# A change to a kernel

A Trainium2 kernel in raw Bass. Each change is traced through the code before it is run; then its result is given, and at the end why.

## The inputs

From the reference program:

~~~python
D_MODEL = 1024
BATCH = 1
SEQ = 512
DEPTH = 1
N_META = 16
GRID_W = 64
Q_BLOCK = 128
HEAD_DIM = 64
ROPE_THETA = 10000.0
EPS = 1e-6
A_HEADS = 8
A_KV_HEADS = 2
A_GROUP = A_HEADS // A_KV_HEADS
A_WIDTH = A_HEADS * HEAD_DIM
A_KV_WIDTH = A_KV_HEADS * HEAD_DIM
B_HEADS = 4
B_VDIM = 2 * HEAD_DIM
B_WIDTH = B_HEADS * B_VDIM
MIX_WIDTH = A_WIDTH + B_WIDTH
IN_WIDTH = A_WIDTH + 2 * A_KV_WIDTH + 3 * B_WIDTH
D_FF = -(-8 * D_MODEL // (3 * 256)) * 256
MLA_HEADS = 8
MLA_Q_RANK = 384
MLA_KV_RANK = 256
MLA_NOPE_DIM = 64
MLA_ROPE_DIM = 32
MLA_V_DIM = 64
MLA_QK_DIM = MLA_NOPE_DIM + MLA_ROPE_DIM
FOX_HEADS = 8
FOX_HEAD_DIM = 64
FOX_WIDTH = FOX_HEADS * FOX_HEAD_DIM
MIX_WIDTH_2 = MLA_HEADS * MLA_V_DIM + FOX_WIDTH
BLOCK_Q = 128
IN_SPLITS = (MLA_Q_RANK, MLA_KV_RANK, MLA_ROPE_DIM, FOX_WIDTH, FOX_WIDTH, FOX_WIDTH, FOX_HEADS)
IN_WIDTH_2 = sum(IN_SPLITS)
PEER_HEADS = 8
N_KEYS = 128
N_EXPERTS = N_KEYS * N_KEYS
PEER_QDIM = 256
PEER_HALF = PEER_QDIM // 2
def setup_inputs(seed=0):
    out = dict(first_inputs(seed))
    for name, value in second_inputs(seed + 1).items():
        if name != "x":
            out[name + "_2"] = value
    return out
def setup_inputs(seed=0):
    import zlib
    import numpy as np
    out = dict(_drawn_inputs(seed))
    spreads = {}
    factors = {'a_q_norm_g': 8.0,
     'a_k_norm_g': 8.0,
     'b_lambda_k1': 8.0,
     'b_lambda_q2': 8.0,
     'b_ada_2': 7.54,
     'norm1_g_2': 8.0,
     'mla_qa_g_2': 8.0,
     'mla_kva_g_2': 8.0,
     'w_uq_2': 2.899,
     'mla_q_g_2': 8.0,
     'mla_k_g_2': 8.0,
     'fox_q_g_2': 8.0,
     'fox_k_g_2': 8.0,
     'norm2_g_2': 8.0}
    for name, (base, spread) in spreads.items():
        noise = np.random.default_rng([zlib.crc32(name.encode()), seed]).standard_normal(out[name].shape)
        drawn = base * np.exp(spread * noise) if base else spread * noise
        out[name] = __import__('jax').numpy.asarray(drawn.astype(out[name].dtype))
    for name, factor in factors.items():
        out[name] = (out[name] * factor).astype(out[name].dtype)
    return out
~~~

## The kernel

This version passes the check below. Parts that the changes do not touch are left out, as marked.

~~~python
from contextlib import ExitStack
import numpy as np
import concourse.bass as bass
from concourse import mybir
ALU = mybir.AluOpType
ACT = mybir.ActivationFunctionType
F32 = mybir.dt.float32
F32R = mybir.dt.float32r
BF16 = mybir.dt.bfloat16
I32 = mybir.dt.int32
U32 = mybir.dt.uint32
AX = mybir.AxisListType
P = 128
D = 1024
KD = D // P
T = 4
META = 16
KEYS = T * P + META
HALF = KEYS // 2
FF = 2816
NF = FF // P
EPS = 1e-6
HD = 64
SCALE = HD ** -0.5
# ... lines 25 to 30 left out
PH, TOPK, NKEYS = 8, 16, 128
# ... lines 32 to 41 left out
HT = P // 2
CHUNK = 4
# ... lines 44 to 49 left out
CH = 2048
W_IN, W_OUT = 0, 9
W_GU = W_OUT + 4
W_DOWN = W_GU + NF
W_IN2 = W_DOWN + NF // 2
W_LAT = W_IN2 + 9
W_O2 = W_LAT + 3
W_PQ = W_O2 + 4
NCHUNK = W_PQ + 8
WR = 6
# ... lines 60 to 69 left out
def build(nc, wst, wada, x_in, meta_in, cols_in, rowsa_in, rowsb_in, rope_in, const_in, pos_in,
          subk_in, peer_u, peer_v, out):
    ctx = ExitStack()
    with ctx:
# ... lines 74 to 77 left out
        def cut(arena, at, *dims):
            n = int(np.prod(dims))
            v = arena[:, at:at + n]
            if len(dims) == 2:
                return v.rearrange("p (a b) -> p a b", a=dims[0])
            if len(dims) == 3:
                return v.rearrange("p (a b c) -> p a b c", a=dims[0], b=dims[1])
            return v
        def over(ap, n):
            return ap.unsqueeze(len(ap.shape)).broadcast_to([*ap.shape, n])
        def each(ap, n):
            return ap.unsqueeze(1).broadcast_to([ap.shape[0], n, *ap.shape[1:]])
        ps = ctx.enter_context(nc.psum_tensor("ps", [P, 8, 512], F32))
        x = sb("x", [P, T, D])
        big_at = -(-nc.sbuf_base // 32) * 32
        big = sb("big", [P, WR * CH + 4224])
        r2 = sb("r2", [P, 17312])
# ... lines 95 to 100 stand in the diff
        rowsa = sb("rowsa", [P, NRA - 512])
        rowsb = sb("rowsb", [P, NRB - D])
        mod = sb("mod", [P, 48])
        gs = sb("gs", [P, 2, KD])
        lnst = sb("lnst", [P, 3, 20])
# ... lines 106 to 115 left out
        ring = cut(big, 0, WR, CH)
        hT = cut(big, WR * CH, KD, KEYS)
        qz = cut(r1, 0, 16, 512)
        kTa = cut(r1, 8192, 2, KEYS)
        kTb = cut(r1, 8192 + 2 * KEYS, 4, KEYS)
        va = cut(r2, 0, T + 1, 128)
        vb = cut(r2, 640, T + 1, 512)
        rope = cut(r2, 3200, 8, 5, HD)
        sqb = cut(r2, 5760, 2, 256)
        raw = cut(r2, 6272, 3, 256)
        xr = cut(r2, 7040, 256)
        ra = cut(r2, 7296, 256)
        rb = cut(r2, 7552, 256)
# ... lines 129 to 137 stand in the diff
        sqo = cut(r2, 16768, 512)
        sst = sb("sst", [P, 4, 64])
        ost = sb("ost", [P, 3, 16])
        coef = sb("coef", [P, 32])
        aT = cut(r1, 0, NF, 512)
        sg = cut(r2, 7168, 2, 512)
        xn1 = cut(r1, 4096, 2, D)
        adar = cut(r2, 0, 4, D)
        crow = cut(r2, 4096, D)
        ctmp = cut(r2, 5120, D)
        gbc = cut(r2, 6144, KD, P)
        def halves(name, byte, n):
            return nc.alloc_sbuf_tensor_at(name, [P, n], F32R, offset=byte)
        w_hi_f = halves("w_hi", r2_at + 4 * 8192, 2 * CH)
# ... lines 152 to 157 stand in the diff
        a_lo_f = halves("a_lo", big_at + 4 * (WR * CH + 2 * D), 2 * D)
        a_hi, a_lo = cut(a_hi_f, 0, 2, 2, 512), cut(a_lo_f, 0, 2, 2, 512)
        h2_lo_f = halves("h2_lo", r2_at, KD * 512)
        w2_hi_f = halves("w2_hi", big_at + 4 * (WR * CH + 4224 + 17312), 2 * CH)
        h2_lo, w2_hi = cut(h2_lo_f, 0, KD, 512), cut(w2_hi_f, 0, 2, CH)
        o2_hi = cut(h2_lo_f, 0, 2, CH)
        w3_hi = cut(halves("w3_hi", big_at + 4 * (WR * CH + 4224 + 17312 + 4096), CH), 0, CH)
        h2_full = cut(r2, 0, KD, 512)
        w_hi, w_lo = cut(w_hi_f, 0, 2, CH), cut(w_lo_f, 0, WR, CH)
        h_hi, h_lo = cut(h_hi_f, 0, KD, KEYS), cut(h_lo_f, 0, KD, 512)
        h_full = cut(r2, 13216, KD, 512)
        kT_mla = cut(r1, 0, 8, 512)
        kT_fox = cut(r1, 4096, 8, 512)
        v_fox = cut(r1, 8192, T, 512)
# ... lines 172 to 175 left out
        qktok = [[cut(r2, at, 8, MLA_QK), cut(r2, at + 768, 8, MLA_QK)] for at in (12960, 14496)]
# ... lines 177 to 181 left out
        latn = cut(big, WR * CH, 640)
        latT = cut(big, WR * CH + 640, 2, 5 * P)
        msq = cut(big, WR * CH + 1920, 2, 8, MLA_QK)
        rp = cut(big, WR * CH + 3456, 4, 8, 16)
        pair_r = cut(halves("pair_r", big_at + 4 * (WR * CH + 3968), 2 * P), 0, 2, P)
        prob2 = cut(big, WR * CH, 4, 512)
        probT2 = cut(big, WR * CH + 2048, 2, 512)
        trig = cut(r1, 10240, 5, T * 16)
        fst = cut(r1, 10560, 3, 16, 4)
        mst = cut(r1, 10752, 3, T, 16)
        logf = cut(r1, 10944, 3, 32)
        fcum = cut(r1, 11040, 2, T, 8)
        lst = cut(r1, 11104, 3, 8)
        sst2 = sst
        qpT = cut(r1, 0, 4, 512)
        subk = cut(r1, 2048, 16, P)
# ... lines 198 to 201 left out
        gtmp = cut(r1, 10240, 2, 256)
        keys = cut(r1, 10720, NKEYS)
        r1_at = big_at + 4 * (WR * CH + 4224 + 17312)
        hd_hi = cut(halves("hd_hi", r1_at + 4 * 4096, KD * DN), 0, KD, DN)
        hd_lo = cut(halves("hd_lo", r1_at + 4 * (4096 + KD * DN), KD * DN), 0, KD, DN)
        uraw = cut(r2, 9216, UR, D)
        uT_hi = cut(halves("uT_hi", r2_at + 4 * (9216 + UR * D), D), 0, 2, KD // 2, P)
        uT_lo = cut(halves("uT_lo", r2_at + 4 * (10240 + UR * D), D), 0, 2, KD // 2, P)
# ... lines 210 to 221 left out
        one = [[cut(r1, CHUNK * P * (2 * b + a), CHUNK, P) for a in range(2)] for b in range(4)]
        slotT = [gates[:, 0, 0:384], gates[:, 0, 384:768], r1[:, 10240:10624]]
        xback = [cut(big, 8192 + D * i, D) for i in range(T)]
        hot = cut(nc.alloc_sbuf_tensor_at("hot", [P, TOPK * SLOTS], BF16, offset=r2_at), 0, TOPK, SLOTS)
        ranks_of = cut(nc.alloc_sbuf_tensor_at("ranks_of", [P, TOPK * SLOTS], BF16, offset=r2_at + 4 * 1024), 0, TOPK, SLOTS)
# ... lines 227 to 231 left out
        picks = [v.rearrange("p (a s) -> p a s", a=2) for v in (gates[:, 0, 768:1024], r1[:, 10848:11104], rowsb[:, 0:256])]
        gring = cut(big, 0, 2, 2 * DT, GB * HT)
        w_of = cut(big, 4096, 2, DN)
        ew_lo = cut(halves("ew_lo", big_at + 4 * 4096, 2 * DN), 0, 2, DN)
        ew_hi = cut(halves("ew_hi", big_at + 4 * (4096 + 2 * DN), 2 * DN), 0, 2, DN)
        v_hi = cut(halves("v_hi", big_at + 4 * 5632, 2 * D), 0, 2, D)
        vraw = cut(r1, 0, VR, D)
        v_lo = cut(halves("v_lo", r1_at, VR * D), 0, VR, D)
# ... lines 240 to 242 left out
        minus = halves("minus", big_at + 4 * (WR * CH + 4096), P)[:]
        hot3 = cut(r1, 3072, TOPK, 16)
        ranks3 = cut(r1, 3328, 2, TOPK)
        bits3 = cut(r1, 3360, 2, TOPK).bitcast(U32)
        topf3 = cut(r1, 3392, 2, TOPK)
        wrap3 = cut(r1, 3424, TOPK)
        e3 = cut(r1, 3440, 2, TOPK)
        expf = cut(r1, 3472, TOPK)
        idx = cut(r1, 3488, SLOTS).bitcast(U32)
        dots = cut(r1, 3616, SLOTS)
        wts = cut(r1, 3744, SLOTS)
# ... lines 254 to 260 left out
        w_used = sem("w_used")
        setup_pool, setup_dve = sem("setup_pool"), sem("setup_dve")
        ln_rms, ln_xn, ln_tr, ln_hT = sem("ln_rms"), sem("ln_xn"), sem("ln_tr"), sem("ln_hT")
        pj_acc, pj_raw, pj_red, pj_rms, pj_tok, pj_tr, pj_ev = (
            sem(n) for n in ("pj_acc", "pj_raw", "pj_red", "pj_rms", "pj_tok", "pj_tr", "pj_ev"))
# ... lines 266 to 275 left out
        w_hi_done, w_lo_done = sem("w_hi_done"), sem("w_lo_done")
        mixt_lo = sem("mixt_lo")
        a_hi_done, a_lo_done = sem("a_hi_done"), sem("a_lo_done")
# ... lines 279 to 310 left out
        in2_jobs = [(n, t) for t in range(T) for n in range(2)] + [(n, t) for n in range(2, 9) for t in range(T)]
        units2 = [(t, (h + 8 * (t == 0)) % HEADS2) for t in range(T) for h in range(HEADS2)]
        pj_jobs = [(n, t) for n in range(9) for t in range(T + (n in (2, 5, 6, 7, 8)))]
        QK = sum(n < 7 for n, _ in pj_jobs)
        ln_base = [0, 5, 9, 13]
# ... lines 316 to 321 stand in the diff
                return w3_hi
            if c < W_LAT:
# ... lines 324 to 330 stand in the diff
        gate_at = (NF - 5, NF - 3)
        def rows_of(t):
            return P if t < T else META
        pv_jobs = []
        for t in range(T):
# ... lines 336 to 339 left out
        pv_of = {s + j: i for i, (t, s, n, h) in enumerate(pv_jobs) for j in range(n)}
# ... lines 341 to 368 left out
        def halves_after(n):
            extra = sum(LOOKUPS.values())
            done = []
            for m in (n, n + 1):
                t, c = m // NCH, m % NCH
                past = m + extra * min(t, DT - 1) + sum(w for at, w in LOOKUPS.items() if at < c and t < DT - 1)
# ... lines 375 to 378 left out
        def _(sp):
            for t in range(T):
                sp.dma_start(x[:, t, :], x_in[t]).then_inc(x_in_s[t], 16)
            for c in range(WR):
                sp.dma_start(ring[:, c, :], wst[c]).then_inc(w_load[c], 16)
            whole = (NCHUNK - WR) // WR
            with sp.Fori(0, whole) as i:
                for c in range(WR):
                    sp.wait_ge(w_used, i * WR + (c + 1))
                    sp.dma_start(ring[:, c, :], wst[bass.ds(i * WR + (WR + c), 1), :, :].rearrange("a p n -> p (a n)")
                                 ).then_inc(w_load[c], 16)
            for c in range(WR * (whole + 1), NCHUNK):
                sp.wait_ge(w_used, c - WR + 1)
                sp.dma_start(ring[:, c % WR, :], wst[c]).then_inc(w_load[c % WR], 16)
# ... lines 393 to 443 left out
                    sp.dma_start(out[t][:, 512 * half:512 * half + 512], xback[t][:, 512 * half:512 * half + 512]).then_inc(y_out, 16)
            sp.wait_ge(y_out, 16 * (2 * DT + 1))
        @block.gpsimd
        def _(pool):
# ... lines 448 to 455 stand in the diff
                pool.tensor_copy(high_of(c), ring[:, c % WR, :]).then_inc(w_hi_done, 1)
                pool.wait_ge(w_hi_done, split_no(c))
                pool.tensor_tensor(w_lo[:, c % WR, :], ring[:, c % WR, :], high_of(c).bitcast(F32),
                                   ALU.subtract).then_inc(w_lo_done, 1)
            pool.wait_ge(exp_done, 32)
            split(W_OUT)
            split(W_OUT + 1)
            pool.wait_ge(exp_done, 16 * (T - 1) + 8)
            split(W_OUT + 2)
            split(W_OUT + 3)
# ... lines 466 to 474 left out
            pool.wait_ge(ln_tr, 13)
            pool.memset(ftok, 0.0)
            pool.drain()
            pool.memset(ftok[:, 0:2, :, HD:HD + 1], SCALE)
            pool.memset(ftok[:, 2:4, :, HD + 1:HD + 2], 1.0)
            pool.drain().then_inc(setup_pool, 1)
            pool.wait_ge(exp2, HEADS2 * (T - 1) + 8)
            split(W_O2)
            split(W_O2 + 1)
            pool.wait_ge(w_used, W_PQ)
# ... lines 485 to 501 left out
        def _(act):
            act.dma_start(const[:], const_in).then_inc(const_in_s, 16)
            act.dma_start(cols[:], cols_in).then_inc(const_in_s, 16)
            act.dma_start(xmeta[0:META, :], meta_in).then_inc(x_in_s[4], 16)
            act.dma_start(ropec, rope_in).then_inc(rope_in_s, 16)
            act.dma_start(ropeg, rowsa_in[:, 0:512].broadcast_to([P, 512])).then_inc(rope_in_s, 16)
# ... lines 508 to 510 left out
            def norm(layer, tiles, junk):
                for t in tiles:
                    o, n = ln_base[layer] + t, rows_of(t)
                    if layer == 0:
                        act.wait_ge(x_in_s[t], 16)
                        if t == 0:
                            act.wait_ge(setup_dve, 1)
                    elif layer == 2:
                        act.wait_ge(down_add, 2 * (t + 1))
                    else:
                        act.wait_ge(out_add, 16 * (layer // 3) + 4 * (t + 1))
                    if t >= 2:
                        act.wait_ge(ln_tr, o - 1)
                    src = xmeta[0:n, :] if t == T else x[:, t, :]
                    act.activation(junk[0:n, t % 2, :], src, ACT.Square, scale=1 / 32, bias=zero[0:n, :],
                                   accum_out=lnst[0:n, 0, o:o + 1])
# ... lines 527 to 533 stand in the diff
                act.wait_ge(pj_red, j + 1)
                act.activation(qst[0:r, j % 4, 1, :], qst[0:r, j % 4, 0, :], ACT.Sqrt,
                               bias=eps[0:r, :]).then_inc(pj_rms, 1)
            def pj_evac(j):
                n, t = pj_jobs[j]
                r, s = rows_of(t), t * P
                act.wait_ge(pj_tr, j + 1)
                if j == 0:
                    act.wait_ge(setup_pool, 1)
                b = ps[:, j % 4, 0:256].rearrange("p (c n) -> p c n", c=2)
                if n in (0, 1, 3, 4):
                    h = 4 * n if n < 2 else 8 + 4 * (n - 3)
                    act.activation(qz[0:64, h:h + 4:2, s:s + P], b[0:64], ACT.Copy)
                    act.activation(qz[64:P, h + 1:h + 4:2, s:s + P], b[64:P], ACT.Copy).then_inc(pj_ev, 1)
                elif n == 2:
                    act.activation(kTa[:, :, s:s + r], b[:, :, 0:r], ACT.Copy).then_inc(pj_ev, 1)
                else:
                    act.activation(kTb[:, 2 * (n - 5):2 * (n - 5) + 2, s:s + r], b[:, :, 0:r],
# ... lines 552 to 558 stand in the diff
                    if j >= 2:
                        act.wait_ge(pj_red, j - 1)
                    if j >= 3:
                        act.wait_ge(pj_tok, j - 2)
                    act.activation(sqb[0:r, j % 2, 0:w], b[:, 0:w], ACT.Square, scale=1 / 8, bias=zero[0:r, :])
                    if n == 2:
                        act.activation(va[0:r, t, :], b[:, P:256], ACT.Copy)
                    act.activation(raw[0:r, j % 3, 0:w], b[:, 0:w], ACT.Copy)
                else:
                    act.activation(vb[0:r, t, (n - 7) * 256:(n - 6) * 256], b, ACT.Copy)
                act.drain().then_inc(pj_raw, 1)
                if 1 <= j <= QK:
                    pj_sqrt(j - 1)
                if 3 <= j < QK + 3:
# ... lines 573 to 586 stand in the diff
                    act.wait_ge(pt_ready, pv_of[s - 4] + 1)
                act.activation(prob[:, s % 4, 0:KEYS].rearrange("p (a b) -> p a b", a=2),
                               ps[:, 2 * (s % 2):2 * (s % 2) + 2, 0:HALF], ACT.Exp,
                               bias=sst[:, 1, s:s + 1], accum_out=sst[:, 2, s:s + 1])
                act.drain().then_inc(exp_done, 1)
            def prob_evac(p):
# ... lines 593 to 595 left out
                act.activation(probT[:, p % 2, 0:512], ps[:, 4 + p % 2, :], ACT.Copy).then_inc(pta_done, 1)
# ... lines 597 to 603 left out
            def sub_root(lo, hi):
                act.activation(ost[:, 1, 4 * lo:4 * hi], ost[:, 0, 4 * lo:4 * hi], ACT.Sqrt,
# ... lines 606 to 618 left out
            def mix_and_norm(first, layer, junk):
                for t in range(T + 1):
                    if t < T:
                        act.wait_ge(mixt_tr, first + t + 1)
                        act.activation(h_hi[:, :, t * P:(t + 1) * P],
                                       ps[:, 0:2, :].rearrange("p a (b n) -> p (a b) n", n=P),
                                       ACT.Copy).then_inc(mixt_ev, 1)
                    if t == T - 1 and not first:
                        high_part(W_GU)
                    if t == 0 and first:
                        act.wait_ge(w_lo_done, split_no(W_O2 + 1))
                        high_part(W_O2 + 2)
                        high_part(W_O2 + 3)
                    if t:
                        norm(layer, [t - 1], junk)
            mix_and_norm(0, 1, xn1)
            def high_act(g):
                if g >= 2:
                    act.wait_ge(w_used, W_DOWN + g - 1)
                act.activation(a_hi[:, g % 2], aT[:, 2 * g:2 * g + 2, :], ACT.Copy).then_inc(a_hi_done, 1)
            high_part(W_GU + 1)
            act.wait_ge(crow_in_s, 16)
            act.activation(ctmp, crow, ACT.Exp, scale=-1.0, bias=zero[:]).then_inc(once_act, 1)
            for f in range(NF):
# ... lines 643 to 648 left out
                high_part(W_GU + f + 2)
                for g in range(2):
                    if f == gate_at[g] + 1:
                        act.wait_ge(gate_acc, g + 1)
                        act.activation(gates[:, g, :].rearrange("p (a b) -> p a b", a=2),
                                       ps[:, 4 + 2 * g:6 + 2 * g, :], ACT.Copy).then_inc(gate_ev, 1)
            high_act(1)
            for g in range(2, NF // 2):
                high_part(W_DOWN + g)
                high_act(g)
            for c in range(3):
                high_part(W_IN2 + c)
            norm(2, range(T), xn)
# ... lines 662 to 664 left out
            def fx_evac(k):
                n, t = 3 + k // T, k % T
                dst = qT_fox if n < 5 else kT_fox
                h = 4 * ((n - 3) % 2)
                act.wait_ge(fx_tr, k + 1)
                act.activation(dst[:, h:h + 4, t * P:(t + 1) * P],
                               ps[:, k % 4, :].rearrange("p (a n) -> p a n", a=4), ACT.Copy).then_inc(fx_ev, 1)
            def latent_squares(t):
                for i, (at, n) in enumerate(((0, QR), (QR, KVR))):
                    act.drain()
                    act.activation(lat_junk[:, 0:n], lat[:, t, at:at + n], ACT.Square, scale=n ** -0.5, bias=zero[:],
# ... lines 676 to 679 left out
            for j in range(9 * T):
# ... lines 681 to 683 left out
                if t == 0 and 2 <= n < 8:
                    high_part(W_IN2 + n + 1)
                b = ps[:, 4 + j % 4, 0:256]
                if n < 3:
                    first = 256 * ((n + 2) % 3)
                    w = min(256, LAT - first)
                    act.activation(lat[:, t, first:first + w], b[:, 0:w], ACT.Copy)
                elif n < 7:
# ... lines 692 to 696 left out
                    act.activation(fraw[:, k % 2, :], b, ACT.Copy)
                else:
                    act.activation(v_fox[:, t, 256 * (n - 7):256 * (n - 6)], b, ACT.Copy)
# ... lines 700 to 715 left out
            act.activation(pair_r[:, 0, :], ident, ACT.Copy)
            act.activation(pair_r[:, 1, :], maskt, ACT.Copy)
            def latent_evac(t):
                for g in range(4):
                    dst = qT_mla if g < 2 else kT_mla
                    act.wait_ge(mq_tr, 4 * t + g + 1)
                    act.activation(dst[0:MLA_QK, 4 * (g % 2):4 * (g % 2) + 4, t * P:(t + 1) * P],
                                   ps[0:MLA_QK, 6 + g % 2, :].rearrange("p (a n) -> p a n", a=4),
                                   ACT.Copy).then_inc(mq_ev, 1)
# ... lines 725 to 733 left out
            for t in range(T):
# ... lines 735 to 741 left out
                act.activation(qtok, ps[:, 2:4, 0:384].rearrange("p a (b n) -> p a b n", n=MLA_QK), ACT.Copy).then_inc(la_free, 1)
# ... lines 743 to 745 left out
                act.activation(v_mla[:, t, :].rearrange("p (h n) -> p h n", h=8), kv[:, :, 64:P], ACT.Copy).then_inc(la_free, 1)
# ... lines 747 to 761 left out
            for i in range(T * HEADS2 + 1):
                if 2 <= i < T * HEADS2:
                    exp_unit(i)
                if i >= 1:
# ... lines 766 to 770 left out
                    act.activation(probT2[:, u % 2, 0:n], ps[:, 2 + u % 2, 0:n], ACT.Copy).then_inc(pt2_done, 1)
            mix_and_norm(T, 3, xn4)
            act.wait_ge(h2_tr, 1)
            act.activation(h2.rearrange("p (a b) -> p a b", a=2), ps[:, 4:6, :], ACT.Copy).then_inc(h2_ev, 1)
            def u_high(s):
# ... lines 776 to 778 left out
                act.activation(uT_hi[:, s % 2], ps[:, in_bank(s), :].rearrange("p (k n) -> p k n", k=KD // 2), ACT.Copy
                               ).then_inc(u_hi_done, 1)
            def v_high(i):
# ... lines 782 to 784 left out
                act.activation(v_hi[:, i % 2, :], vraw[:, i % VR, :], ACT.Copy).then_inc(v_hi_done, 1)
            def w_high(i):
# ... lines 787 to 789 left out
                act.activation(ew_hi[:, i % 2, :], w_of[:, i % 2, :], ACT.Copy).then_inc(ew_hi_done, 1)
# ... lines 791 to 796 left out
            def u_rest(s):
# ... lines 798 to 800 left out
                act.activation(uT_lo[:, s % 2], ps[:, in_bank(s), :].rearrange("p (k n) -> p k n", k=KD // 2), ACT.Copy
                               ).then_inc(u_lo_done, 1)
            for c in range(17):
                if c < 16:
# ... lines 805 to 807 left out
                    act.activation(qpT[:, c % 4, :], ps[:, c % 4, :], ACT.Copy).then_inc(qp_ev, 1)
                if c >= 1:
                    act.wait_ge(sk_acc, c)
                    act.activation(scf[:, :, (c - 1) * P:c * P],
                                   ps[:, 4 + (c - 1) % 4, :].rearrange("p (t n) -> p t n", t=T),
                                   ACT.Copy).then_inc(sk_ev, 1)
            def slots_evac(t):
                act.wait_ge(slot_tr, t + 1)
                act.activation(slotT[t], ps[:, 2, 0:384], ACT.Copy).then_inc(slot_ready, 1)
# ... lines 817 to 827 left out
            act.activation(minus, ident, ACT.Copy, scale=-1.0).then_inc(minus_ready, 1)
# ... lines 829 to 841 left out
            for t in range(DT):
                for c in range(NCH):
                    n = t * NCH + c
                    h, at = n * CHUNK // HT, n * CHUNK % HT
                    if at == 0:
                        stage_free(act, h)
                    act.wait_ge(g_acc, n + 1)
                    act.activation(stage[h % 2][:, :, at:at + CHUNK],
                                   ps[:, 5 + n % 3, :].rearrange("p (t e) -> p e t", t=CHUNK), ACT.Copy).then_inc(g_ev, 1)
# ... lines 851 to 885 left out
        def _(v):
            v.memset(zero[:], 0.0)
            v.memset(eps[:], EPS)
            v.drain().then_inc(setup_dve, 1)
            def norm(layer, tiles, buf):
                tiles = list(tiles)
                def scaled(t):
                    o, n = ln_base[layer] + t, rows_of(t)
                    v.wait_ge(ln_rms, o + 1)
                    v.reciprocal(lnst[0:n, 2, o:o + 1], lnst[0:n, 1, o:o + 1])
                    v.drain()
                    src = xmeta[0:n, :] if t == T else x[:, t, :]
                    v.tensor_scalar(buf[0:n, t % 2, :], src, lnst[0:n, 2, o:o + 1], None, ALU.mult).then_inc(ln_xn, 1)
                def evac(t):
                    o, n = ln_base[layer] + t, rows_of(t)
                    v.wait_ge(ln_tr, o + 1)
                    b = 2 if layer in (1, 3) else 2 * (t % 2)
# ... lines 903 to 910 stand in the diff
                        v.tensor_tensor(dst, src, over(g, n), ALU.mult)
                        v.drain()
# ... lines 913 to 919 stand in the diff
                        v.tensor_tensor(full, full, over(mod[:, 0:KD], n), ALU.add)
                        v.drain()
                    v.tensor_copy(high, full)
                    v.drain()
                    v.tensor_tensor(low, full, high.bitcast(F32), ALU.subtract).then_inc(ln_hT, 1)
                return scaled, evac
            def norm_all(layer, tiles, buf):
                scaled, evac = norm(layer, tiles, buf)
                for t in tiles:
                    scaled(t)
                    if t:
# ... lines 931 to 944 stand in the diff
                v.wait_ge(pj_raw, j + 1)
                v.tensor_reduce(qst[0:r, j % 4, 0, 0:hh],
                                sqb[0:r, j % 2, 0:64 * hh].rearrange("p (h d) -> p h d", h=hh), AX.X, ALU.add)
                if hh == 2:
                    v.memset(qst[0:r, j % 4, 0, 2:4], 1.0)
                v.drain().then_inc(pj_red, 1)
            def pj_rope(j):
                n, t = pj_jobs[j]
                r, hh = rows_of(t), 2 if n == 2 else 4
# ... lines 954 to 958 left out
                src = raw[0:r, j % 3, 0:w].rearrange("p (h d) -> p h d", h=hh)
                a = xr[0:r, 0:w].rearrange("p (h d) -> p h d", h=hh)
                v.tensor_tensor(a, src, over(qst[0:r, j % 4, 2, 0:hh], HD), ALU.mult)
# ... lines 962 to 972 left out
                if n == 2:
                    dst = tok[0:r, j % 3, :].rearrange("p (h two d) -> p h two d", h=2, two=2)
                    rb3 = rb[0:r, 0:w].rearrange("p (h d) -> p h d", h=hh)
                    v.tensor_tensor(dst[:, :, 0, :], straight, rb3, ALU.add)
                    v.tensor_tensor(dst[:, :, 1, :], straight, rb3, ALU.add)
# ... lines 978 to 993 left out
            v.tensor_tensor(neglam[:, 0:1], neglam[:, 3:4], neglam[:, 2:3], ALU.subtract)
            v.drain()
            v.tensor_scalar(neglam[:, 1:2], neglam[:, 0:1], LAM_INIT, None, ALU.subtract)
            v.drain()
            def low_part(c):
                v.wait_ge(w_hi_done, split_no(c))
                v.tensor_tensor(w_lo[:, c % WR, :], ring[:, c % WR, :], high_of(c).bitcast(F32),
                                ALU.subtract).then_inc(w_lo_done, 1)
            def mixed_low(first, t, low):
                v.wait_ge(mixt_ev, first + t + 1)
                at = slice(t * P, (t + 1) * P)
                v.tensor_tensor(low[:, :, at], ps[:, 0:2, :].rearrange("p a (b n) -> p (a b) n", n=P),
                                h_hi[:, :, at].bitcast(F32), ALU.subtract).then_inc(mixt_lo, 1)
# ... lines 1007 to 1028 left out
            def head_out(i):
# ... lines 1030 to 1036 left out
                else:
                    at = 512 + P * h
                    v.tensor_scalar(mixed[:, t, at:at + P], ps[:, 6 + i % 2, o:o + P], sst[:, 3, s:s + 1], None,
                                    ALU.mult).then_inc(o_done, 1)
            def sub_norm(t):
# ... lines 1042 to 1045 left out
                v.tensor_tensor(o, o, over(ost[:, 2, 4 * t:4 * t + 4], P), ALU.mult)
# ... lines 1047 to 1063 left out
            mixed_low(0, 0, h_lo)
            sub_norm(2)
            sub_norm(T - 1)
            def low_act(g):
                v.wait_ge(a_hi_done, g + 1)
                v.tensor_tensor(a_lo[:, g % 2], aT[:, 2 * g:2 * g + 2, :], a_hi[:, g % 2].bitcast(F32),
                                ALU.subtract).then_inc(a_lo_done, 1)
            scaled, evac = norm(1, range(T), xn1)
            for t in range(T):
                if t + 1 < T:
                    mixed_low(0, t + 1, h_lo)
                else:
                    low_part(W_GU)
# ... lines 1077 to 1097 left out
            for f in range(NF):
# ... lines 1099 to 1108 left out
                for g in range(2):
                    if f == gate_at[g] - 1:
# ... lines 1111 to 1115 left out
                        v.tensor_copy(gbc, over(mod[:, 24 * g + 16:24 * g + 24], P)).then_inc(gbc_ready, 1)
# ... lines 1117 to 1147 left out
            v.tensor_tensor(logf[:, 2, :], logf[:, 2, :], logf[:, 1, :], ALU.subtract).then_inc(once_dve, 1)
# ... lines 1149 to 1154 left out
            for q, quarter in ((2, 0.25), (3, 0.0)):
# ... lines 1156 to 1162 left out
                src = ang
                for part in (PI2_A, PI2_B, PI2_C):
                    v.scalar_tensor_tensor(out=red, in0=turn, scalar=-part, in1=src, op0=ALU.mult, op1=ALU.add)
                    v.drain()
                    src = red
# ... lines 1168 to 1179 left out
            v.wait_ge(setup_pool, 3)
            for k in range(17):
# ... lines 1182 to 1188 left out
                if k >= 1:
# ... lines 1190 to 1196 left out
                    src = fraw[:, q % 2, :].rearrange("p (h d) -> p h d", h=4)
# ... lines 1198 to 1205 left out
                    at = HD if isk else HD + 1
# ... lines 1207 to 1220 left out
            def latent_turn(t):
# ... lines 1222 to 1224 left out
                dst = latT[:, t % 2, :].rearrange("p (a n) -> p a n", a=5)
# ... lines 1226 to 1234 left out
            for t in range(T):
# ... lines 1236 to 1254 left out
                for i, buf in bufs:
                    lo, hi = buf[:, :, 64:80], buf[:, :, 80:96]
# ... lines 1257 to 1299 left out
            for t in range(DT):
                full = hT[:, :, t * P:t * P + P]
                v.tensor_copy(hd_hi[:, :, t * P:t * P + P], full)
                v.drain()
                v.tensor_tensor(hd_lo[:, :, t * P:t * P + P], full, hd_hi[:, :, t * P:t * P + P].bitcast(F32),
                                ALU.subtract).then_inc(hd_ready, 1)
# ... lines 1306 to 1381 left out
            def u_low(s):
                v.wait_ge(u_hi_done, s + 1)
                v.tensor_tensor(uT_lo[:, s % 2], ps[:, in_bank(s), :].rearrange("p (k n) -> p k n", k=KD // 2),
                                uT_hi[:, s % 2].bitcast(F32), ALU.subtract).then_inc(u_lo_done, 1)
            def v_low(i):
                v.wait_ge(v_hi_done, i + 1)
                v.tensor_tensor(v_lo[:, i % VR, :], vraw[:, i % VR, :], v_hi[:, i % 2, :].bitcast(F32),
                                ALU.subtract).then_inc(v_lo_done, 1)
# ... lines 1390 to 1398 left out
            def w_low(i):
                v.wait_ge(ew_hi_done, i + 1)
                v.tensor_tensor(ew_lo[:, i % 2, :], w_of[:, i % 2, :], ew_hi[:, i % 2, :].bitcast(F32),
                                ALU.subtract).then_inc(ew_lo_done, 1)
# ... lines 1403 to 1417 left out
            for t in range(DT):
                v.wait_ge(slot_ready, t + 1)
                for c in range(NCH):
# ... lines 1421 to 1425 left out
                    for k in range(CHUNK):
                        at = CHUNK * c + k
                        mk = v.tensor_scalar(one[n % 4][1][:, k, :], keys, slotT[t][:, P + at:P + at + 1],
                                             slotT[t][:, 2 * P + at:2 * P + at + 1], ALU.is_equal, ALU.mult)
# ... lines 1430 to 1436 left out
            def picks3(h, a):
# ... lines 1438 to 1441 left out
                v.tensor_tensor(hot3, over(ranks3[:, a, :], TOPK), each(iota, TOPK), ALU.is_equal)
# ... lines 1443 to 1465 left out
            def weights3(h):
                at = slice(TOPK * h, TOPK * h + TOPK)
                s = DT * PH + h
                v.wait_ge(gate3, h + 1)
                v.tensor_reduce(gst[:, 0, s:s + 1], gate[:, DT, at], AX.X, ALU.add)
# ... lines 1471 to 1474 left out
                v.scalar_tensor_tensor(out=wts[:, at], in0=dots[:, at], scalar=gst[:, 1, s:s + 1], in1=gate[:, DT, at],
# ... lines 1476 to 1496 left out
            def finish3(part):
# ... lines 1498 to 1500 left out
                elif part == 1:
                    v.tensor_tensor(yacc[:, 0, :], yacc[:, 0, :], gates[:, 1, :], ALU.mult)
# ... lines 1503 to 1509 left out
            for i in range(NE):
# ... lines 1511 to 1525 left out
                for h, part in tops_at(i):
# ... lines 1527 to 1529 left out
                    elif part == 2:
# ... lines 1531 to 1536 left out
            for t in range(DT):
                for half in range(2):
                    v.wait_ge(v_acc, NE + 2 * t + half)
                    y = ps[:, 2 + 2 * t + half, :]
                    v.tensor_tensor(y, y, gates[:, 1, 512 * half:512 * half + 512], ALU.mult)
# ... lines 1542 to 1545 left out
        def _(pe):
            pe.wait_ge(const_in_s, 32)
            def norm(layer, tiles, buf):
                for t in tiles:
                    o, n = ln_base[layer] + t, rows_of(t)
                    pe.wait_ge(ln_xn, o + 1)
                    if layer in (1, 3):
                        b = 2
                        if t:
                            pe.wait_ge(ln_hT, o)
                    else:
                        b = 2 * (t % 2)
                        if t >= 2:
                            pe.wait_ge(ln_hT, o - 1)
                    for k in range(KD):
# ... lines 1561 to 1589 stand in the diff
                    pj_transposes(j - 3)
            pe.wait_ge(pj_ev, QK)
            pe.wait_ge(pj_raw, len(pj_jobs))
            pe.wait_ge(setup_pool, 2)
            def scores(s):
# ... lines 1595 to 1637 left out
            def linear_high_first(c, t, bank, low, low_ready):
                whi, wlo = [w.rearrange("p (k n) -> p k n", k=KD) for w in (high_of(c), w_lo[:, c % WR, :])]
                at = slice(t * P, (t + 1) * P)
                for k in range(KD):
                    pe.matmul(ps[:, bank, 0:256], h_hi[:, k, at], whi[:, k, :], start=(k == 0), stop=False)
                    pe.matmul(ps[:, bank, 0:256], h_hi[:, k, at], wlo[:, k, :], start=False, stop=False)
                low_ready()
                for k in range(KD):
                    mm = pe.matmul(ps[:, bank, 0:256], low[:, k, at], whi[:, k, :], start=False, stop=(k == KD - 1))
                return mm
            def linear_split(c, t, bank, low):
                w_parts = [w.rearrange("p (k n) -> p k n", k=KD) for w in (high_of(c), w_lo[:, c % WR, :])]
                for k in range(KD):
                    for i, (w, h) in enumerate(passes(w_parts, (h_hi, low))):
                        mm = pe.matmul(ps[:, bank, 0:256], h[:, k, t * P:(t + 1) * P], w[:, k, :],
                                       start=(k == 0 and i == 0), stop=(k == KD - 1 and i == 2))
                return mm
            def mixed_linear(src, first, c0, layer, buf, low, ready):
                def transposes(t):
# ... lines 1657 to 1660 left out
                    for k in range(KD):
                        mm = pe.transpose(ps[:, k // 4, P * (k % 4):P * (k % 4) + P], src[:, t, P * k:P * k + P], ident)
                    mm.then_inc(mixt_tr, 1)
                transposes(0)
                for t in range(T):
# ... lines 1666 to 1669 left out
                    for n in range(4):
                        pe.wait_ge(w_lo_done, split_no(c0 + n))
                        if t:
                            pe.wait_ge(out_add, 4 * (first + t - 1) + n + 1)
                        if t == 0 and n == 0:
                            pe.wait_ge(mixt_ev, first + 1)
                            mm = linear_high_first(c0, 0, 4, low, lambda: pe.wait_ge(mixt_lo, first + 1))
                        else:
                            mm = linear_split(c0 + n, t, 4 + n, low)
# ... lines 1679 to 1681 left out
                        if t == T - 1:
                            pe.drain().then_inc(w_used, 1)
                        if t and n == 1:
                            norm(layer, [t - 1], buf)
            pe.wait_ge(o_done, NPV)
            mixed_linear(mixed, 0, W_OUT, 1, xn1, h_lo, lambda t: pe.wait_ge(mix_ready, t + 1))
            def gate_up(f, u, lo, hi):
                w_parts = [w.rearrange("p (k u n) -> p k u n", k=KD, u=2)
                           for w in (high_of(W_GU + f), w_lo[:, (W_GU + f) % WR, :])]
                for k in range(KD):
                    for i, (w, h) in enumerate(passes(w_parts, (h_hi, h_lo))):
                        mm = pe.matmul(ps[:, 2 * (f % 2) + u, lo:hi], w[:, k, u, :], h[:, k, lo:hi],
                                       start=(k == 0 and i == 0), stop=(k == KD - 1 and i == 2))
                return mm
            for f in range(NF):
                pe.wait_ge(w_lo_done, split_no(W_GU + f))
                if f >= 2:
                    pe.wait_ge(act_ready, f - 1)
                if f == 0:
                    pe.wait_ge(ln_hT, 8)
                    gate_up(0, 0, 0, DN)
                    norm(1, [T - 1], xn1)
                    gate_up(0, 1, 0, DN)
                    pe.wait_ge(ln_hT, 9)
# ... lines 1706 to 1711 left out
                pe.drain().then_inc(w_used, 1)
# ... lines 1713 to 1721 left out
            for f in range(NF):
                c, g = W_DOWN + f // 2, f // 2
                pe.wait_ge(w_lo_done, split_no(c))
                pe.wait_ge(a_lo_done, g + 1)
                w_parts = [w.rearrange("p (j n) -> p j n", j=2) for w in (high_of(c), w_lo[:, c % WR, :])]
# ... lines 1727 to 1734 left out
                if f % 2:
                    pe.drain().then_inc(w_used, 1)
# ... lines 1737 to 1745 left out
            for j in range(9 * T):
# ... lines 1747 to 1749 left out
                pe.wait_ge(w_lo_done, split_no(c))
                pe.wait_ge(ln_hT, 9 + t + 1)
# ... lines 1752 to 1755 left out
                if t == T - 1:
                    pe.drain().then_inc(w_used, 1)
# ... lines 1758 to 1785 left out
            def latent_transposes(t):
                pe.wait_ge(la_n, t + 1)
                for k in range(5):
                    bank, at = (0, P * k) if k < 3 else (1, P * (k - 3))
# ... lines 1790 to 1823 left out
            pe.drain().then_inc(w_used, 3)
# ... lines 1825 to 1853 left out
            mixed_linear(mixed2, T, W_O2, 3, xn4, mid_lo, lambda t: pe.wait_ge(o2_done, NU))
            def queries(c, lo, hi):
                wt = ring[:, (W_PQ + c // 2) % WR, :].rearrange("p (k n) -> p k n", k=KD)
# ... lines 1857 to 1861 left out
            pe.wait_ge(ln_hT, 16)
# ... lines 1863 to 1865 left out
            pe.wait_ge(ln_hT, 17)
            for c in range(2):
                queries(c, DN, T * P).then_inc(qp_acc, 1)
            pe.drain().then_inc(w_used, 1)
# ... lines 1870 to 1874 left out
            for c in range(17):
                if 2 <= c < 16:
# ... lines 1877 to 1880 left out
                    if c % 2:
                        pe.drain().then_inc(w_used, 1)
# ... lines 1883 to 1892 left out
            def u_transposes(s):
# ... lines 1894 to 1902 left out
                for k in range(KD // 2):
                    at = P * (KD // 2 * half + k)
# ... lines 1905 to 2060 left out
~~~

## The check

Each version is built for the chip and then run in the instruction-level simulator with its race detector on. The run must end, and the outputs must be finite and agree with the reference within bounds. A version can fail by a data race, a semaphore race, a deadlock, NaN or inf, wrong values, a read of memory that it has not written, or a refusal by the build. The simulator fills memory that was never written with NaN and refuses most reads of bytes that still belong to an earlier tile.

## Change 1, to the kernel above

~~~diff
--- before.py
+++ after.py
@@ -95,6 +95,7 @@
         r2_at = big_at + 4 * (WR * CH + 4224)
         assert nc.sbuf_base == r2_at + 4 * 17312
         r1 = sb("r1", [P, 11360])
+        assert nc.sbuf_base == r2_at + 4 * (17312 + 11360)
         gates = sb("gates", [P, 2, D])
         const = sb("const", [P, NCONST])
         cols = sb("cols", [P, NCOL])
@@ -129,9 +130,11 @@
         tok = cut(r2, 7808, 3, 256)
         qst = cut(r2, 8576, 4, 3, 4)
         mixed = cut(r2, 8832, T, D)
-        xmeta = cut(r2, 8832, D)
-        ropec = cut(r2, 9856, 4, 5, HD)
-        ropeg = cut(r2, 11136, 8, HD)
+        xmeta = cut(r2, 7552, D)
+        ropec = cut(r2, 5760, 4, 5, HD)
+        ropeg = cut(r2, 7040, 8, HD)
+        xn0 = cut(r1, 8192, 2, D)
+        meta_full = cut(r2, 8624, KD, META)
         xn = cut(r2, 12928, 2, D)
         prob = cut(r2, 12928, 4, 5 * P)
         probT = cut(r2, 15488, 2, 640)
@@ -152,6 +155,9 @@
         w_lo_f = halves("w_lo", big_at, WR * CH)
         h_hi_f = halves("h_hi", big_at + 4 * WR * CH, KD * KEYS)
         h_lo_f = halves("h_lo", r2_at + 4 * 13216, KD * 512)
+        w0_hi = cut(halves("w0_hi", r2_at + 4 * 8832, 2 * CH), 0, 2, CH)
+        meta_hi, meta_lo = (cut(halves(f"meta_{n}", big_at + 4 * (WR * CH + 4224 + 17312 + 11360 + D * i), D), 0, KD, P)
+                            for i, n in enumerate(("hi", "lo")))
         mid_f = halves("mid", r2_at + 4 * 4096, 2 * CH)
         mid_hi, mid_lo = cut(mid_f, 0, 2, CH), cut(mid_f, 0, KD, 512)
         a_hi_f = halves("a_hi", big_at + 4 * WR * CH, 2 * D)
@@ -316,6 +322,8 @@
         def chunk(eng, c):
             eng.wait_ge(w_load[c % WR], 16 * (c // WR + 1))
         def high_of(c):
+            if c < W_OUT:
+                return w0_hi[:, c % 2, :]
             if c < W_GU:
                 return (mid_hi if c < W_OUT + 2 else w2_hi)[:, (c - W_OUT) % 2, :]
             if c == W_IN2 + 2:
@@ -324,7 +332,7 @@
                 return (w_hi if c < W_IN2 else w2_hi)[:, (c - W_GU) % 2, :]
             return (w2_hi if c < W_O2 + 2 else o2_hi)[:, (c - W_O2) % 2, :]
         def split_no(c):
-            return c - W_OUT + 1 - (W_O2 - W_LAT if c >= W_O2 else 0)
+            return c + 1 - (W_O2 - W_LAT if c >= W_O2 else 0)
         def passes(w_parts, h_parts):
             (whi, wlo), (hhi, hlo) = w_parts, h_parts
             return ((whi, hhi), (wlo, hhi), (whi, hlo))
@@ -448,8 +456,13 @@
             pool.memset(qz, 0.0)
             pool.memset(va[:, T, :], 0.0)
             pool.memset(vb[:, T, :], 0.0)
+            pool.memset(gates[:], 0.0)
             pool.drain().then_inc(setup_pool, 1)
-            pool.wait_ge(ln_tr, T + 1)
+            for c in range(W_IN, W_OUT):
+                pool.wait_ge(w_hi_done, split_no(c))
+                pool.tensor_tensor(w_lo[:, c % WR, :], ring[:, c % WR, :], high_of(c).bitcast(F32),
+                                   ALU.subtract).then_inc(w_lo_done, 1)
+            pool.wait_ge(w_used, W_OUT)
             pool.memset(prob[:, :, KEYS:5 * P], 0.0).then_inc(setup_pool, 1)
             def split(c):
                 chunk(pool, c)
@@ -527,7 +540,20 @@
                     act.drain()
                     act.activation(lnst[0:n, 1, o:o + 1], lnst[0:n, 0, o:o + 1], ACT.Sqrt,
                                    bias=eps[0:n, :]).then_inc(ln_rms, 1)
-            norm(0, range(T + 1), xn)
+            def high_part(c):
+                chunk(act, c)
+                if 2 <= c < W_OUT:
+                    act.wait_ge(w_used, c - 1)
+                if W_IN2 <= c < W_IN2 + 3:
+                    act.wait_ge(a_lo_done, 6)
+                    act.wait_ge(w_used, W_IN2 - 2)
+                elif W_GU + 2 <= c < W_LAT:
+                    act.wait_ge(w_used, c - 1)
+                act.activation(high_of(c), ring[:, c % WR, :], ACT.Copy).then_inc(w_hi_done, 1)
+            norm(0, range(T), xn0)
+            high_part(W_IN)
+            norm(0, [T], xn0)
+            high_part(W_IN + 1)
             def pj_sqrt(j):
                 n, t = pj_jobs[j]
                 r = rows_of(t)
@@ -552,7 +578,11 @@
                                    ACT.Copy).then_inc(pj_ev, 1)
             for j, (n, t) in enumerate(pj_jobs):
                 r = rows_of(t)
+                if t == 0 and 1 <= n < 8:
+                    high_part(W_IN + n + 1)
                 act.wait_ge(pj_acc, j + 1)
+                if j == 0:
+                    act.wait_ge(setup_dve, 2)
                 b = ps[0:r, 4 + j % 4, 0:256]
                 if n < 7:
                     w = P if n == 2 else 256
@@ -573,14 +603,6 @@
                     pj_evac(j - 3)
             act.wait_ge(once_dve, LAM_SUMS)
             act.activation(neglam[:, 2:4], neglam[:, 0:2], ACT.Exp, bias=zero[:]).then_inc(once_act, 1)
-            def high_part(c):
-                chunk(act, c)
-                if W_IN2 <= c < W_IN2 + 3:
-                    act.wait_ge(a_lo_done, 6)
-                    act.wait_ge(w_used, W_IN2 - 2)
-                elif W_GU + 2 <= c < W_LAT:
-                    act.wait_ge(w_used, c - 1)
-                act.activation(high_of(c), ring[:, c % WR, :], ACT.Copy).then_inc(w_hi_done, 1)
             def softmax(s):
                 act.wait_ge(max_ready, s + 1)
                 if s >= 4:
@@ -903,8 +925,14 @@
                     src = ps[:, b:b + 2, :].rearrange("p a (b n) -> p (a b) n", n=P)[:, :, 0:n]
                     dst = hT[:, :, t * P:t * P + n]
                     g = [cols[:, C_G1:C_G1 + KD], cols[:, C_GF:C_GF + KD], gs[:, 0, :], gs[:, 1, :]][layer]
-                    if layer == 0:
-                        v.tensor_tensor(dst, src, over(g, n), ALU.mult).then_inc(ln_hT, 1)
+                    if t == T:
+                        v.wait_ge(setup_pool, 1)
+                        v.tensor_tensor(meta_full, src, over(g, n), ALU.mult)
+                        v.drain()
+                        v.tensor_copy(meta_hi[:, :, 0:META], meta_full)
+                        v.drain()
+                        v.tensor_tensor(meta_lo[:, :, 0:META], meta_full, meta_hi[:, :, 0:META].bitcast(F32),
+                                        ALU.subtract).then_inc(ln_hT, 1)
                         return
                     if layer == 3:
                         shift = mod[:, 24:24 + KD]
@@ -913,7 +941,7 @@
                         v.tensor_tensor(dst, dst, over(shift, n), ALU.add).then_inc(ln_hT, 1)
                         return
                     at = slice(t * P, t * P + n)
-                    full, high, low = (h_full if layer == 1 else h2_full)[:, :, at], h_hi[:, :, at], (h_lo if layer == 1 else h2_lo)[:, :, at]
+                    full, high, low = (h_full if layer < 2 else h2_full)[:, :, at], h_hi[:, :, at], (h_lo if layer < 2 else h2_lo)[:, :, at]
                     v.tensor_tensor(full, src, over(g, n), ALU.mult)
                     v.drain()
                     if layer == 2:
@@ -931,14 +959,14 @@
                         evac(t - 1)
                 evac(tiles[-1])
             v.wait_ge(const_in_s, 32)
-            norm_all(0, range(T + 1), xn)
+            norm_all(0, range(T + 1), xn0)
             v.wait_ge(rope_in_s, 48)
             for kind in range(4):
                 for sw in range(2):
                     v.scalar_tensor_tensor(out=rope[:, 2 * kind + sw], in0=ropec[:, 2 * (kind // 2) + sw],
                                            scalar=1.0 if kind % 2 else SCALE, in1=each(ropeg[:, 2 * kind + sw, :], 5),
                                            op0=ALU.mult, op1=ALU.mult)
-            v.drain()
+            v.drain().then_inc(setup_dve, 1)
             def pj_reduce(j):
                 n, t = pj_jobs[j]
                 r, hh = rows_of(t), 2 if n == 2 else 4
@@ -1561,29 +1589,35 @@
                         mm = pe.transpose(ps[:, b + k // 4, P * (k % 4):P * (k % 4) + n],
                                           buf[0:n, t % 2, P * k:P * k + P], ident[0:n, 0:n])
                     mm.then_inc(ln_tr, 1)
-            norm(0, range(T + 1), xn)
-            def linear(c, t, bank, r=P, w=256):
-                wt = ring[:, c % WR, :].rearrange("p (k n) -> p k n", k=KD)
+            def linear_in(n, t, bank):
+                w_parts = [w.rearrange("p (k n) -> p k n", k=KD) for w in (high_of(W_IN + n), w_lo[:, (W_IN + n) % WR, :])]
+                h_parts = [h[:, :, t * P:(t + 1) * P] for h in (h_hi, h_lo)] if t < T else (meta_hi, meta_lo)
                 for k in range(KD):
-                    mm = pe.matmul(ps[0:r, bank, 0:w], hT[:, k, t * P:t * P + r], wt[:, k, 0:w],
-                                   start=(k == 0), stop=(k == KD - 1))
+                    for i, (w, h) in enumerate(passes(w_parts, h_parts)):
+                        mm = pe.matmul(ps[:, bank, 0:256], h[:, k, :], w[:, k, :],
+                                       start=(k == 0 and i == 0), stop=(k == KD - 1 and i == 2))
                 return mm
             def pj_transposes(j):
                 n, t = pj_jobs[j]
                 r = rows_of(t)
                 pe.wait_ge(pj_tok, j + 1)
+                if j == 0:
+                    pe.wait_ge(ln_hT, T + 1)
                 if j >= 4:
                     pe.wait_ge(pj_ev, j - 3)
                 for c in range(2):
                     mm = pe.transpose(ps[:, j % 4, P * c:P * c + r], tok[0:r, j % 3, P * c:P * c + P], ident[0:r, 0:r])
                 mm.then_inc(pj_tr, 1)
             for j, (n, t) in enumerate(pj_jobs):
-                chunk(pe, W_IN + n)
+                if j == 0:
+                    norm(0, range(2), xn0)
+                if n == 0 and t + 2 <= T:
+                    norm(0, [t + 2], xn0)
+                pe.wait_ge(w_lo_done, split_no(W_IN + n))
                 pe.wait_ge(ln_hT, t + 1)
                 if j >= 4:
                     pe.wait_ge(pj_raw, j - 3)
-                mm = linear(W_IN + n, t, 4 + j % 4, rows_of(t))
-                mm.then_inc(pj_acc, 1)
+                linear_in(n, t, 4 + j % 4).then_inc(pj_acc, 1)
                 if j + 1 == len(pj_jobs) or pj_jobs[j + 1][0] != n:
                     pe.drain().then_inc(w_used, 1)
                 if 3 <= j < QK + 3:
~~~

### Trace

1. The hunks, in diff order.
- Build-time assert that `r1` ends at float 17312+11360 past `r2_at`.
- `xmeta` to r2 7552, `ropec` to 5760, `ropeg` to 7040. New `xn0` (r1 8192) and `meta_full` (r2 8624).
- New F32R views: `w0_hi` (r2 8832), and `meta_hi`/`meta_lo` on the two halves of `gates`.
- `high_of` gains c < 9; `split_no(c)` becomes c+1, with the W_O2 correction kept.
- Pool: memset of `gates`, nine in-place subtracts, and the `prob` memset waits `w_used` 9 instead of `ln_tr` 5.
- ACT: `high_part` moved up with a new guard. Chunks 0 and 1 are split around the norm, the others at t == 0. A wait `setup_dve` 2 is added at j == 0.
- DVE: layer 0 evacuates into `h_hi`/`h_lo`; the meta tile goes to `meta_*`. The drain after the rope products increments `setup_dve`.
- PE: `linear` is replaced by the three-pass `linear_in`, with norm transposes interleaved into the projections.

2. Do the new views overlap live neighbours in `r2`? `rope` ends at 3200+2560=5760. `ropec` is 5760..7040 (over `sqb`, `raw`), `ropeg` 7040..7552 (over `xr`, `ra`), `xmeta` 7552..8576 (over `rb`, `tok`). `qst` ends at 8624; `meta_full` is 8624..8752; `w0_hi` is 8832..12928, exactly `mixed`. `h_lo` and `h_full` share 13216..17312, over `prob`, `probT` and `sqo`. Each overlap needs an order.

3. `ropec` against `sqb`/`raw`: ACT writes those first at j=0, after `act.wait_ge(setup_dve, 2)`. The second increment sits on the DVE drain after the eight rope products, so their reads are finished. `ropeg` against `xr`/`ra`: both users are DVE, the writer later and after that drain. `xmeta` against `rb`/`tok`: ACT's square of tile 4 precedes `ln_rms` 5, which DVE awaited before `scaled(4)`; DVE writes `tok` only after those steps. These close.

4. `xn0` is r1 8192..10240, over `kTa` (8192..9248) and part of `kTb`. The first writer of `kTa` is `pj_evac` of job 8, after `pj_tr` 9. PE read `xn0` for tile 4 at j=2, earlier in program order, and the Trainium skill's TensorE page states that MATMULs start and end in program order. `pool.memset(qz, 0.0)` ends at 8192, so it misses `xn0`. Closed.

5. `mixed` and `prob` against the new readers. `head_out` follows attention work that PE runs after all nine chunks, so `w0_hi` is dead by then. The Pool tail memset of `prob` waits `w_used` 9, which PE raises by a drain after each chunk; the ninth follows the last read of `h_lo`. Scores then wait `setup_pool` 2. Had the old `ln_tr` wait stayed, it would not have covered `h_lo`; the new one does.

6. Does the new PE order deadlock with ACT and DVE? PE j=0: transposes tiles 0 and 1, then tile 2, waiting `ln_hT` 1. ACT's square for tile 2 waits `ln_tr` 1 and for tile 3 waits `ln_tr` 2; both come from `norm(0, range(2), xn0)`. ACT then does `high_part(0)`, needing only `w_load`, and tile 4, needing `ln_tr` 3. PE issued tile 2 before its wait on `w_lo_done` 1. DVE runs scaled 0,1, evac 0, scaled 2, evac 1, scaled 3, evac 2, scaled 4, evac 3, evac 4. Tile 4 is transposed at PE j=2 after `ln_xn` 5 and `ln_hT` 3, both reachable. No `pj_raw` wait occurs before j=4, so ACT waiting for `setup_dve` 2 does not hold PE before it has transposed tile 4 at j=2. `evac(4)` waits `setup_pool` 1, which Pool raises with no earlier wait.

7. Weight rotation. `high_part(2)` is at ACT j=4 and waits `w_used` 1: chunk 0 is finished, and with it Pool's read of `w0_hi[0]`, since PE had waited for `w_lo_done`. PE raises it at j=3, before `pj_transposes(0)`. At the middle, n=5, `high_part(6)` waits `w_used` 5; ring slot 0 was reloaded after `w_used` 1, and `w_load[0]` ≥ 32 is the wait. Last: n=7 splits chunk 8 with `w_used` 7. PE at chunk n needs `w_lo_done` n+1, and ACT made chunk n at the start of n-1. No cycle appears.

8. Semaphore counts. ACT raises `w_hi_done` 1..9 and Pool awaits each before its own 10th for `W_OUT`; thus `split_no(9)` is 10 and two engines do not mix at one threshold there. `w_lo_done` is raised only by Pool through 9. Visible users (`low_part`, `linear_split`, `gate_up`, `mixed_linear`) all go through `split_no`; hidden lines are not judged. `W_O2` subtracts the three unsplit latent chunks, as before.

9. PSUM. Norm transposes use banks 0..3, `linear_in` 4 + j%4. The first projection transpose waits `ln_hT` 5, so DVE has finished all norm reads of banks 0..3. Banks 4..7 recur at j=4 behind `pj_raw` 1, carried by an ACT drain. DVE reads one PSUM input per evac. One start per bank with 24 passes closes the accumulation.

10. Meta operands. `linear_in` for t=4 reads all 128 columns of `meta_hi`/`meta_lo`, while DVE writes only 16. Are the other 112 unwritten? `pool.memset(gates[:], 0.0)` fills both halves: `gates` starts right after `r1`, at float 16512+17312+11360, the offset used, and the new assert fixes its predecessor. DVE waits `setup_pool` 1 before writing; PE waits `ln_hT` 5. Only rows 0..15 are evacuated. The zeros enter under an F32 name and are read as F32R; whether the builder objects is not shown, and the Trainium skill does not say. Zero is exact in both.

11. Layer 0 values. `full` is src times g, `high` its copy, `low` the difference in the bytes of `full`, with drains between; layer 1 follows the same lines. Each chunk multiplies high·high, low·high and high·low, so the result is the earlier projection split into parts, less low·low. `h_hi` keeps stride 528 in the `hT` area; layer 1 rewrites it only after attention. ACT first writes `gates` at `gate_ev`, long after job 40 reads `meta_*`.

12. Space: no allocation grows, since the new names are placed views; sizes are multiples of 32 bytes, so the assert holds (11360·4 = 45440 = 1420·32).

13. Weighing: no fault followed from the printed lines. The riskiest new access is ACT writing `sqb`/`raw` over `ropec`, closed by `act.wait_ge(setup_dve, 2)`; next is the padded meta stationary, closed by the `gates` memset. The remaining risk is the F32 zeros read as F32R and unseen uses of the removed `linear`. The forecast is a pass.

Verdict before the run: it passes the check (chance of passing: 80 in 100).

### Result

The version read memory that it had not written, or went out of bounds.

~~~text
RuntimeError: Attempt to read data for sbuf tensor meta_hi_54 (id: 30) accessed memory that's potentially conflicting with
  - gates (line 75, 
~~~

## Trying a fix

The message refuses a read of `meta_hi_54` (id 30) over bytes that `gates` still owns; it is cut after "line 75". `meta_hi` lies on `gates[:, 0, :]`. Change 1 zeroes it by `pool.memset(gates[:], 0.0)`, then `evac(4)` writes only `meta_hi[:, :, 0:META]`, 16 columns of 128 in each of 8 blocks. `linear_in` at t == T reads all 128, so 8 * 112 = 896 columns are read under one name and owned by another. Step 10 raised the naming but judged only the value. The repair can write the padding through the views, before `setup_pool` 1, which DVE already awaits. `meta_lo` has the same slip on `gates[:, 1, :]`. A copy on Pool follows its printed F32 to F32R `tensor_copy(high_of(c), ...)`; the other F32R operands of `linear_in` are written in full through their views.

~~~diff
--- before.py
+++ after.py
@@ -458,4 +458,7 @@
             pool.memset(vb[:, T, :], 0.0)
             pool.memset(gates[:], 0.0)
+            pool.drain()
+            for i, part in enumerate((meta_hi, meta_lo)):
+                pool.tensor_copy(part, gates[:, i, :].rearrange("p (k n) -> p k n", k=KD))
             pool.drain().then_inc(setup_pool, 1)
             for c in range(W_IN, W_OUT):
~~~

The zeros now belong to `meta_hi` and `meta_lo`. A drain separates the memset from the copies, and a second one carries `setup_pool` 1, so its count stays and DVE's 16 columns come later. Each copy reads and writes the same addresses, as the `w_lo` subtracts over `ring` do. `gates` is next written in whole halves by ACT. Space is unchanged. The main risk is a second fault in the reordered layer 0 that this early read hid. A pass is likelier. Chance of passing: 77 in 100.

The patched version passed the check.

The run confirms that the zeros, once written through `meta_hi` and `meta_lo`, satisfy the check; the patched version was not run on a chip. The patch only quiets the check: each copy puts the same zeros back at the same addresses. It keeps all of the change and costs a drain and two Pool copies. Another place to mend is `linear_in`, whose meta tile could take only `META` columns, as the removed `linear` did with `r`.

## Why change 1 failed

The deciding rule is the check's: most reads of bytes that still belong to an earlier tile, this matmul's among them, are refused, whatever values they hold. Before the change `linear` took `hT[:, k, t * P:t * P + r]`, the very columns that DVE had written under the same name, so no padding was read. In the failing version PE is already ordered behind the memset by `setup_pool` 1 and `ln_hT` 5, and the bytes are zeros, so a chip would read zeros either way (not run).

The trace in hindsight. Step 10 went wrong. It reached the right operand, then closed with the `gates` memset because the addresses matched. It even noted that "The zeros enter under an F32 name and are read as F32R", but took this for a question of dtype and of the builder. It assumed that ownership follows the address.

Step 13 repeats the mistake by calling that memset the line that closes the access, and ranks the danger as the second risk. Its forecast of a pass fell with that. The patched version leaves the values as they were, so step 10's judgement of the values holds.

Steps 6 and 7 hold: chunk 8 is split at n=7 with `w_used` 7, which agrees with `act.wait_ge(w_used, c - 1)`, and tile 4 needs `ln_tr` 3, by `o - 1` with o=4.

To carry over. When a tensor is placed by address over another one and its readers take more columns than its writers fill, check that the padding was written under the reader's own name; equal addresses and correct ordering do not satisfy this simulator.
